# A change to a kernel

A Trainium2 kernel in Tile for eight cores. Each change is traced through the code before it is run; then its result is given, and at the end why.

## The inputs

From the reference program:

~~~python
D_MODEL = 1024
BATCH = 1
SEQ = 1024
DEPTH = 1
MIX_WIDTH = D_MODEL
ATTN_WIDTH = MIX_WIDTH // 2
RET_WIDTH = MIX_WIDTH - ATTN_WIDTH
HEAD_DIM = 64
N_Q_HEADS = ATTN_WIDTH // HEAD_DIM
N_KV_HEADS = 2
GQA_GROUP = N_Q_HEADS // N_KV_HEADS
WINDOW = 128
BLOCK = 128
RET_HEADS = 4
RET_DK = RET_WIDTH // RET_HEADS
RET_DV = RET_WIDTH // RET_HEADS
CHUNK = 128
D_FF = 4 * D_MODEL
EPS = 1e-6
NEG_INF = -1e30
IN_SPLITS = (ATTN_WIDTH, N_KV_HEADS * HEAD_DIM, N_KV_HEADS * HEAD_DIM, RET_HEADS * RET_DK, RET_HEADS * RET_DK, RET_HEADS * RET_DV, RET_WIDTH)
IN_WIDTH = ATTN_WIDTH + 2 * N_KV_HEADS * HEAD_DIM + 2 * RET_HEADS * RET_DK + RET_HEADS * RET_DV + RET_WIDTH
kernel_name = 'hybrid_swa_sink_retention_adaln_block'
_drawn_inputs = setup_float32
def setup_float32(seed: int = 0) -> dict:
    key = jax.random.key(0)
    ks = jax.random.split(key, 14)
    f32 = jnp.float32
    def normal(k, shape, scale):
        return jax.random.normal(k, shape, f32) * scale
    return {
        'x': normal(ks[0], (BATCH, SEQ, D_MODEL), 1.0),
        'c': normal(ks[1], (BATCH, D_MODEL), 1.0),
        'norm1_g': 1.0 + normal(ks[2], (DEPTH, D_MODEL), 0.05),
        'norm2_g': 1.0 + normal(ks[3], (DEPTH, D_MODEL), 0.05),
        'w_ada': normal(ks[4], (DEPTH, D_MODEL, 6 * D_MODEL), 0.5 * D_MODEL ** -0.5),
        'b_ada': normal(ks[5], (DEPTH, 6 * D_MODEL), 0.02),
        'w_in': normal(ks[6], (DEPTH, D_MODEL, IN_WIDTH), D_MODEL ** -0.5),
        'q_norm_g': 1.0 + normal(ks[7], (DEPTH, HEAD_DIM), 0.05),
        'k_norm_g': 1.0 + normal(ks[8], (DEPTH, HEAD_DIM), 0.05),
        'sinks': normal(ks[9], (DEPTH, N_Q_HEADS), 0.5),
        'ret_norm_g': 1.0 + normal(ks[10], (DEPTH, RET_WIDTH), 0.05),
        'w_out': normal(ks[11], (DEPTH, MIX_WIDTH, D_MODEL), MIX_WIDTH ** -0.5),
        'w_mlp1': normal(ks[12], (DEPTH, D_MODEL, D_FF), D_MODEL ** -0.5),
        'w_mlp2': normal(ks[13], (DEPTH, D_FF, D_MODEL), D_FF ** -0.5),
    }
def setup_float32(seed=0):
    import zlib
    import numpy as np
    out = dict(_drawn_inputs(seed))
    spreads = {}
    factors = {'norm1_g': 3.787,
     'q_norm_g': 8.0,
     'k_norm_g': 8.0,
     'sinks': 200.0,
     'ret_norm_g': 7.364,
     'norm2_g': 8.0}
    for name, (base, spread) in spreads.items():
        noise = np.random.default_rng([zlib.crc32(name.encode()), seed]).standard_normal(out[name].shape)
        drawn = base * np.exp(spread * noise) if base else spread * noise
        out[name] = __import__('jax').numpy.asarray(drawn.astype(out[name].dtype))
    for name, factor in factors.items():
        out[name] = (out[name] * factor).astype(out[name].dtype)
    return out
def setup_inputs():
    return {k: jnp.asarray(v).astype(jnp.bfloat16) for k, v in setup_float32(0).items()}
~~~

## The kernel

This version passes the check below. Parts that the changes do not touch are left out, as marked.

~~~python
import numpy as np
import ml_dtypes
from concourse import bass, mybir
from concourse.libnrt import (
    PhysicalAddress,
    get_dma_mask_from_physical,
    logical_to_physical_core_id,
)
from concourse.kernels.custom_comms.operand import DstId, remote_transfer
BF = mybir.dt.bfloat16
F32 = mybir.dt.float32
ACT = mybir.ActivationFunctionType
OP = mybir.AluOpType
AX = mybir.AxisListType
P = 128
D = 1024
# ... lines 17 to 27 left out
def _tables():
    q = np.arange(P)[:, None]
    k = np.arange(2 * P)[None, :]
    dist = q + P - k
    dist_t = np.where((dist >= 0) & (dist < P), dist, 1e35).astype(np.float32)
    j = np.arange(P)[:, None]
# ... lines 34 to 42 stand in the diff
    for r in range(8):
        pair, c = divmod(r, 2)
        for b in range(2):
            n = 2 * pair + b
            for h in range(2):
                lg = np.log1p(-np.exp2(-5.0 - (2 * c + h)))
                cf[r, :, b * 2 + h] = P ** -0.5 * np.exp(-lg * (P * n + pos + 1))
                cf[r, :, 4 + b * 2 + h] = np.exp(lg * (P * n + pos + 1))
                cf[r, :, 12 + b * 2 + h] = np.exp(2.0 * lg * (P * n + pos + 1))
        for hh in range(4):
            cf[r, :, 8 + hh] = -np.exp2(-(4.0 * c + hh + 1))
    packed = np.ascontiguousarray(cb.astype(ml_dtypes.bfloat16)).view(np.float32)
    return eye, np.concatenate([packed, cf.astype(np.float32)], axis=2)
# ... lines 56 to 69 left out
def kernel(tc, ins, outs):
# ... lines 71 to 76 left out
    def send(cc, plan, engines=(mybir.EngineType.Pool,), extra=None, local=None, settle=()):
        for arm in tc.SwitchCoreId(list(engines), n=n_arms):
# ... lines 79 to 82 left out
            for dst_rank, n_eng, src, dst, sem in plan(r):
                pd = logical_to_physical_core_id(base + dst_rank, arm.node_id_4 & 1, trn_type="TRN2")
                routes.append((get_dma_mask_from_physical(arm.pa.phys, pd), pd, n_eng, src, dst, sem))
            routes.sort(key=lambda route: bin(route[0]).count("1"))
            for reach, pd, n_eng, src, dst, sem in routes:
# ... lines 88 to 93 left out
                transfers.append(
                    remote_transfer(
# ... lines 96 to 98 left out
                        src=src,
                        dst=dst,
# ... lines 101 to 104 left out
            elif transfers:
                cc.remote_dma_fused(transfers, local_sem=local)
                if settle:
                    n_open, sources = settle
                    cc.wait_inc(local, n_open * bin(taken).count("1"), acquire_for_writing=sources, block_collective=True)
# ... lines 110 to 118 left out
    ):
        def sb(name, shape, dt=BF):
            return one.tile(list(shape), dt, name=name)
        def ps_mm():
            return pmm.tile([P, 512], F32, name="mm")
        def ps_sc():
            return psc.tile([P, 512], F32, name="sc")
        def ps_tp():
            return ptp.tile([P, 8, P], BF, name="tp")
        def ps_oo():
            return poo.tile([P, 512], F32, name="oo")
        ada1_r = sb("ada1_r", [P, 9, 16], F32)
# ... lines 131 to 145 stand in the diff
        c_sb = sb("c_sb", [P, 1])
        nc.scalar.dma_start(out=c_sb[:], in_=ins["c"].rearrange("o p -> p o"))
        eye = sb("eye", [P, P])
        nc.scalar.dma_start(out=eye[:], in_=eye_d[:, :])
        ap1 = sb("ap1", [P, 2048])
        for q in range(2):
            nc.sync.dma_start(out=ap1[:, q * 1024 : (q + 1) * 1024], in_=ins["w_ada"][0, :, q * 1024 : (q + 1) * 1024])
        nc.sync.dma_start(out=x_sb[:, 1, :], in_=ins["x"][0, P : 2 * P, :])
        v1 = sb("v1", [56, P])
# ... lines 155 to 161 stand in the diff
        wa = win[:, 0:3072].rearrange("p (t c) -> p t c", t=8)
        wk = win[:, 3072:7168].rearrange("p (t c) -> p t c", t=8)
        wq = win[:, 7168:9216].rearrange("p (t c) -> p t c", t=8)
        wg = win[:, 9216:11264].rearrange("p (t c) -> p t c", t=8)
        w_in = ins["w_in"][0].rearrange("(t p) c -> p t c", p=P)
        for t in range(0, 8, 4):
            for lo, col in ((256, 512), (320, 640)):
                nc.sync.dma_start(
                    out=wa[:, t : t + 4, lo : lo + 64], in_=w_in[:, t : t + 4, bass.ds(core_s * 64 + col, 64)]
# ... lines 171 to 179 stand in the diff
            nc.sync.dma_start(out=wk[:, t : t + 2, 0:256], in_=w_in[:, t : t + 2, bass.ds(core_s * 256 + 1280, 256)])
            nc.sync.dma_start(out=wk[:, t : t + 2, 256:512], in_=w_in[:, t : t + 2, bass.ds(core_s * 256 + 1792, 256)])
        ap2 = sb("aslot", [P, 4096])
        for q in range(8):
            nc.sync.dma_start(out=ap2[:, q * 512 : (q + 1) * 512], in_=ins["w_ada"][0, :, 2048 + q * 512 : 2560 + q * 512])
        for t in range(0, 8, 2):
            nc.sync.dma_start(out=wq[:, t : t + 2, :], in_=w_in[:, t : t + 2, bass.ds(core_s * 256 + 768, 256)])
        for t in range(0, 8, 2):
            nc.sync.dma_start(out=wg[:, t : t + 2, :], in_=w_in[:, t : t + 2, bass.ds(core_s * 256 + 2304, 256)])
        wo = sb("wo", [P, 8, D])
        for g in range(4):
            half = core_s if g < 2 else 1 - core_s
            w_out = ins["w_out"][0, bass.ds(half * 256 + 512 * (g % 2), 256), :].rearrange("(t p) c -> p t c", p=P)
            for t in range(2):
                for hf in range(2):
# ... lines 195 to 202 stand in the diff
            for t in range(0, 8, 2):
                nc.sync.dma_start(out=w1[:, t : t + 2, f : f + 256], in_=w1_d[:, t : t + 2, f : f + 256])
        w2_d = ins["w_mlp2"][0].rearrange("(t p) c -> p t c", p=P)
        w2a = sb("w2a", [P, 16, 512])
        ident = eye[:]
# ... lines 208 to 213 stand in the diff
        nc.vector.memset(zeros[:], 0.0)
        eps_t = sb("eps_t", [P, 1], F32)
        nc.vector.memset(eps_t[:], EPS)
        b44 = sb("b44", [P, 1], F32)
        nc.vector.memset(b44[:], 44.0)
        one_t = sb("one_t", [P, 1], F32)
        nc.vector.memset(one_t[:], 1.0)
# ... lines 221 to 225 left out
        def rstd(dst, src, n):
            _n[0] += 1
            tmp = one.tile(list(dst.shape), F32, name=f"lnv{_n[0]}")
            nc.scalar.activation(out=tmp[:], in_=src, func=ACT.Ln, bias=eps_t[: dst.shape[0], :], scale=1.0 / n)
# ... lines 230 to 247 stand in the diff
            ss1 = sb("ss1", [P, 2], F32)
            rs1 = sb("rs1", [P, 2], F32)
            sp1 = sb("sp1", [P, 4], F32)
            def x_square(b):
                junk = two.tile([P, D], BF, name="junk")
                nc.scalar.activation(
                    out=junk[:, 0:512], in_=x_sb[:, b, 0:512], func=ACT.Square, accum_out=sp1[:, 2 * b : 2 * b + 1]
                )
                nc.vector.scalar_tensor_tensor(
                    out=junk[:, 512:1024], in0=x_sb[:, b, 512:1024], scalar=1.0, in1=x_sb[:, b, 512:1024],
# ... lines 258 to 265 left out
            def x_transpose(b):
                dg = two.tile([P, P], BF, name="dg")
                nc.vector.tensor_scalar(out=dg[:], in0=ident, scalar1=rs1[:, b : b + 1], scalar2=None, op0=OP.mult)
                pxs = []
                for hf in range(2):
                    px = ps_sc()
# ... lines 272 to 278 left out
            def x_copy(b, pxs):
                for hf in range(2):
                    dst = hx[:, hf * 4 : hf * 4 + 4, b, :]
                    src = pxs[hf][:].rearrange("p (j r) -> p j r", j=4)
# ... lines 283 to 301 left out
            inc = cc.remote_dma_broadcast_einops(
                ada1_r[:, 0:8, :], ada1_s[:], remote_sem=s_ada1, repeat="R p f -> S p R f"
            )
            cc.wait_inc(s_ada1, inc, acquire=[ada1_r[:, 0:8, :]])
            v1t = sb("v1t", [P, 56], F32)
            tp = ps_tp()
# ... lines 308 to 344 left out
            for b in range(2):
                for t in range(8):
                    if b == 1 and t < 4:
                        nc.scalar.activation(
                            out=h[:, t, b, :], in_=hx[:, t, b, :], func=ACT.Identity,
                            scale=g1[:, t : t + 1], bias=ada1[:, t : t + 1],
# ... lines 351 to 363 left out
            v2t = sb("v2t", [P, 12], F32)
# ... lines 365 to 377 left out
                sq = two.tile([P, 5, 64], F32, name="sq")
# ... lines 379 to 421 left out
            scs, prs, pts, mxs, dens = {}, {}, {}, {}, {}
            def att_scores(b):
# ... lines 424 to 427 left out
                for g in range(2):
                    sc = ps_sc() if b else ps_mm()
# ... lines 430 to 446 left out
            def att_exp(b):
# ... lines 448 to 451 left out
                prs[b] = two.tile([P, 4, 256], BF, name="pr")
# ... lines 453 to 455 left out
                for hh in range(4):
                    nc.scalar.activation(
# ... lines 458 to 460 left out
                        bias=nm[:, hh : hh + 1],
                        accum_out=den[:, hh : hh + 1],
# ... lines 463 to 465 left out
            def att_transpose(b, act=False):
                tp = ps_tp()
                for hh in range(4):
                    for kb in range(2):
                        nc.tensor.transpose(tp[:, hh * 2 + kb, :], prs[b][:, hh, kb * P : (kb + 1) * P], ident)
                pts[b] = two.tile([P, 8, P], BF, name="pt")
                if act:
                    nc.scalar.copy(out=pts[b][:], in_=tp[:])
                else:
                    nc.vector.tensor_copy(out=pts[b][:], in_=tp[:])
            def att_den(b):
                den, es = dens[b]
                nc.vector.tensor_tensor(out=den[:], in0=den[:], in1=es[:], op=OP.add)
                nc.vector.reciprocal(out=den[:], in_=den[:])
            pos = {}
            def att_values(b):
                if not pos:
                    pos[0] = ps_oo()
                prev = halo if b == 0 else kv_own[0]
                po = pos[0][:, b * 256 : (b + 1) * 256]
                for hh in range(4):
                    for kb in range(2):
                        nc.tensor.matmul(
                            po[:, hh * 64 : hh * 64 + 64],
                            lhsT=pts[b][:, hh * 2 + kb, :],
                            rhs=(prev if kb == 0 else kv_own[b])[:, 256:320],
                            start=kb == 0,
                            stop=kb == 1,
                        )
            def att_norm(b):
                po = pos[0][:, b * 256 : (b + 1) * 256]
                ao = two.tile([P, 4, 64], BF, name="ao")
                nc.vector.tensor_tensor(
                    out=ao[:],
                    in0=po.rearrange("p (h d) -> p h d", d=64),
                    in1=dens[b][0][:].unsqueeze(2).broadcast_to([P, 4, 64]),
# ... lines 502 to 519 stand in the diff
                    nc.tensor.matmul(pa[:, s : s + 1], lhsT=ap2[:, s * P : (s + 1) * P], rhs=cact[:], start=True, stop=True)
                nc.vector.tensor_copy(out=ada2_s[:], in_=pa[:, 0:32])
                inc = cc.remote_dma_broadcast_einops(
# ... lines 523 to 552 stand in the diff
                        nc.tensor.matmul(o, lhsT=st[:, hh, 0:128], rhs=vv[:, 0, v_h], start=True, stop=False)
                    else:
                        nc.tensor.matmul(o, lhsT=st[:, hh, 128:256], rhs=vv[:, 0, v_h], start=True, stop=False)
# ... lines 556 to 586 stand in the diff
            nc.vector.scalar_tensor_tensor(
                out=qkg[:], in0=v2t[:, 8:9], scalar=0.125, in1=v2t[:, 9:10], op0=OP.mult, op1=OP.mult
# ... lines 589 to 601 left out
            cc.wait_inc(s_halo, 8, acquire=[halo[:]])
# ... lines 603 to 635 left out
            cc.wait_inc(s_u, 16, acquire=[u_r[:]])
            ret_q(0)
            tp = ps_tp()
            for hh in range(2):
                for b in range(2):
                    nc.tensor.transpose(tp[:, hh * 2 + b, :], kk[:, b, hh * P : (hh + 1) * P], ident)
            ret_q(1)
            att_exp(1)
            att_max(0)
# ... lines 645 to 846 stand in the diff
                    settle=(len(pieces), [t[:] for t in ys]) if i == len(pieces) - 1 else (),
                )
~~~

## The check

Each version is built for the chip and then run in the instruction-level simulator with its race detector on. The run must end, and the outputs must be finite and agree with the reference within bounds. A version can fail by a data race, a semaphore race, a deadlock, NaN or inf, wrong values, a read of memory that it has not written, or a refusal by the build. The simulator fills memory that was never written with NaN and refuses most reads of bytes that still belong to an earlier tile. Tile gives a tile its slot at its first write; tiles of one tag take their slots in the order in which the code first writes them, while other ready work may be reordered; a deadlock over slots is found when the kernel is built. The race detector takes semaphore waits and drains, with what follows from them, as order. Queue order serves between TensorE's matmuls and transposes, except in the row-tile case below; on another engine it does not order a compute instruction's write after an earlier compute instruction's read, whatever the distance. It also counts as data races, when nothing orders them, two engines on one PSUM bank and 32-partition quadrant, reads included; two matmuls from different row tiles of one tiling mode into one bank and quadrant; and two Pool instructions in which different Q7 cores both read or both write the same 16 partitions, the cores being counted from each operand's start partition. A wait on an engine's compute instruction covers its earlier compute instructions. Most reads of SBUF or PSUM bytes last written under another tensor's name are refused, padding included.

## Change 1, to the kernel above

~~~diff
--- before.py
+++ after.py
@@ -34,9 +34,9 @@
     i = np.arange(P)[None, :]
     tri = (i >= j).astype(np.float32)
     first = np.full((P, P), 1e35, np.float32)
-    cb = np.zeros((8, P, 6 * P), np.float32)
+    cb = np.zeros((8, P, 7 * P), np.float32)
     for r in range(8):
-        cb[r] = np.concatenate([first if r < 2 else dist_t[:, :P], dist_t, tri, np.ones((P, P), np.float32), tri], axis=1)
+        cb[r] = np.concatenate([first if r < 2 else dist_t[:, :P], dist_t, tri, np.ones((P, P), np.float32), tri, np.roll(np.eye(P, dtype=np.float32), 64 * (r % 2), axis=0)], axis=1)
     eye = np.eye(P, dtype=np.float32).astype(ml_dtypes.bfloat16)
     cf = np.zeros((8, P, 16), np.float64)
     pos = np.arange(P)
@@ -131,15 +131,14 @@
         ada2_r = sb("ada2_r", [P, 9, 32], F32)
         halo = sb("halo", [P, 320])
         u_r = sb("u_r", [P, 4, 256])
-        ma_r = sb("ma_r", [P, 2, P])
-        mr_r = sb("mr_r", [P, 2, P])
-        h2_peer = sb("h2_peer", [P, 8, P])
+        ma_r = [sb(f"ma_r{b}", [P, 2, 64]) for b in range(2)]
+        mr_r = [sb(f"mr_r{b}", [P, 2, 64]) for b in range(2)]
+        h2_r = [sb(f"h2_r{b}", [P, 8, 64]) for b in range(2)]
+        x1_r = [sb(f"x1_r{b}", [P, 4, 64]) for b in range(2)]
         pb_r = [sb(f"pb_r{i}", [P, 512]) for i in range(2)]
-        pieces = [(0, 256), (256, 256), (512, 256), (768, 192), (960, 64)]
-        y_last = sb("y_last", [P, 7, 256])
-        y_r = [sb(f"y_r{i}", [P, 7, n])[:] for i, (_, n) in enumerate(pieces[:3])]
-        y_r += [y_last[:, :, lo - 768 : lo - 768 + n] for lo, n in pieces[3:]]
-        shared = [ada1_r, ada2_r, halo, u_r, ma_r, mr_r, h2_peer, *pb_r, *y_r[:3], y_last]
+        pieces = [(1, 0, 256), (1, 256, 256), (0, 0, 256), (0, 256, 192), (0, 448, 64)]
+        y_r = [sb(f"y_r{i}", [P, 8, 256]) for i in range(4)]
+        shared = [ada1_r, ada2_r, halo, u_r, *ma_r, *mr_r, *h2_r, *x1_r, *pb_r, *y_r]
         nc.scalar.preload_act_table_set("natural_log_exp_and_others")
         x_sb = sb("x_sb", [P, 2, D])
         nc.sync.dma_start(out=x_sb[:, 0, :], in_=ins["x"][0, 0:P, :])
@@ -155,7 +154,6 @@
         nc.scalar.dma_start(out=v1[0:48, :], in_=ins["b_ada"].rearrange("o (r p) -> (o r) p", p=P))
         nc.scalar.dma_start(out=v1[48:56, :], in_=ins["norm1_g"].rearrange("o (r p) -> (o r) p", p=P))
         core_s = nc.sync.partition_id() % 2
-        core_e = nc.tensor.partition_id() % 2
         pid_p = nc.gpsimd.partition_id()
         core_p = pid_p % 2
         win = sb("wslot", [P, 11264])
@@ -171,9 +169,9 @@
                 )
             for u in (t, t + 2):
                 nc.sync.dma_start(out=wa[:, u : u + 2, 0:256], in_=w_in[:, u : u + 2, bass.ds(core_s * 256, 256)])
-        tab = sb("tab", [P, 400], F32)
-        cb = tab[:, 0:384].bitcast(BF)
-        cf = tab[:, 384:400]
+        tab = sb("tab", [P, 464], F32)
+        cb = tab[:, 0:448].bitcast(BF)
+        cf = tab[:, 448:464]
         v2 = sb("v2", [12, P])
         snk = sb("snk", [P, 4])
         for t in range(0, 8, 2):
@@ -195,8 +193,6 @@
                     nc.sync.dma_start(
                         out=wo[:, 2 * g + t, hf * 512 : hf * 512 + 512], in_=w_out[:, t, hf * 512 : hf * 512 + 512]
                     )
-        x_own = sb("x_own", [P, D])
-        nc.sync.dma_start(out=x_own[:], in_=ins["x"][0, bass.ds(core_s * 128, 128), :])
         w1 = sb("w1", [P, 8, 2048])
         w1_d = ins["w_mlp1"][0].rearrange("(t p) c -> p t c", p=P)
         for f in range(0, 2048, 256):
@@ -208,6 +204,7 @@
         dist0 = cb[:, 0:512].rearrange("p (a k) -> p a k", a=2)[:, :, 0:128]
         dist1 = cb[:, 128:384].rearrange("p (a k) -> p a k", a=2)
         mask3 = cb[:, 384:768]
+        perm = cb[:, 768:896]
         ones_sq = sb("ones_sq", [P, P])
         nc.vector.memset(ones_sq[:], 1.0)
         zeros = sb("zeros", [P, 512])
@@ -230,18 +227,18 @@
             nc.scalar.activation(out=dst, in_=tmp[:], func=ACT.Exp, scale=-0.5)
         eng = mybir.EngineType
         with (
-            tc.collective(replica_groups=[list(range(8))], shared_outs=[s[:] for s in shared], sems=15) as cc,
+            tc.collective(replica_groups=[list(range(8))], shared_outs=[s[:] for s in shared], sems=17) as cc,
             tc.manual_schedule(engines={eng.PE, eng.Activation, eng.DVE, eng.Pool}),
         ):
-            (s_ada1, s_ada2, s_halo, s_u, s_ma, s_mr, s_h2, s_l0, s_l1, s_pb0, s_pb1, *s_y) = cc.sems
+            (s_ada1, s_ada2, s_halo, s_u, s_ma, s_mr, s_m0, s_h2a, s_h2b, s_l0, s_l1, s_pb0, s_pb1, *s_y) = cc.sems
             def warm(n, width=512, pool=ps_oo):
                 w = pool()
                 if pool is ps_tp:
                     w = w[:].rearrange("p a b -> p (a b)").bitcast(F32)
                 for _ in range(n):
                     nc.tensor.matmul(w[:, 0:width], lhsT=ones_sq[:], rhs=zeros[:, 0:width], start=True, stop=True)
-            mixa = sb("mixa", [P, 2, 2, P])
-            mixr = [sb(f"mixr{t}", [P, 2, P]) for t in range(2)]
+            mixa = [sb(f"mixa{b}", [P, 2, P]) for b in range(2)]
+            mixr = [sb(f"mixr{b}", [P, 2, P]) for b in range(2)]
             warm(8)
             hx = sb("hx", [P, 8, 2, P])
             h = sb("h", [P, 8, 2, P])
@@ -502,18 +499,30 @@
                     op=OP.mult,
                 )
                 prs[b] = ao
+            def ps_tf():
+                return ps_tp()[:].rearrange("p a b -> p (a b)").bitcast(F32)
             def att_out(b):
-                tp = ps_tp()
+                px = ps_tf()
                 for t in range(2):
-                    nc.tensor.transpose(tp[:, t, :], prs[b][:, 2 * t : 2 * t + 2, :].rearrange("p a d -> p (a d)"), ident)
-                nc.scalar.copy(
-                    out=mixa[:, b, :, :], in_=tp[:, 0:2, :]
-                )
+                    nc.tensor.matmul(
+                        px[:, t * P : (t + 1) * P],
+                        lhsT=prs[b][:, 2 * t : 2 * t + 2, :].rearrange("p a d -> p (a d)"),
+                        rhs=perm, start=True, stop=True,
+                    )
+                nc.scalar.copy(out=mixa[b][:].rearrange("p t r -> p (t r)"), in_=px[:, 0:256])
+            xts = [sb(f"xt{b}", [P, 512]) for b in range(2)]
+            def x_flip(b):
+                px = ps_tf()
+                for t in range(8):
+                    nc.tensor.matmul(
+                        px[:, t * 64 : t * 64 + 64], lhsT=x_sb[:, b, t * P : (t + 1) * P], rhs=perm[:, 0:64], start=True, stop=True
+                    )
+                return px
             rq = sb("rq", [P, 2, 256])
             ada2_s = sb("ada2_s", [P, 32], F32)
             ada2 = sb("ada2", [P, 32], F32)
-            gate = sb("gate", [P, 4, 512])
-            gd = sb("gd", [P, 16, P])
+            gate = sb("gate", [P, 512])
+            gd = sb("gd", [P, 4, P])
             def ada2_send():
                 pa = ps_tp()[:].rearrange("p a b -> p (a b)").bitcast(F32)
                 for s in range(32):
@@ -523,30 +532,15 @@
                     ada2_r[:, 0:8, :], ada2_s[:], remote_sem=s_ada2, repeat="R p f -> S p R f"
                 )
                 cc.wait_inc(s_ada2, inc, acquire=[ada2_r[:, 0:8, :]])
-            def gate_diag(engine, i):
-                for j in range(4):
-                    col = (i // 2) * 24 + (i % 2) * 4 + j
-                    engine.tensor_scalar(
-                        out=gd[:, i * 4 + j, :], in0=ident, scalar1=ada2[:, col : col + 1], scalar2=None, op0=OP.mult
-                    )
-            def gate_matmul(i):
-                pg = (ps_mm() if i < 2 else ps_tp())[:]
-                if i >= 2:
-                    pg = pg.rearrange("p a b -> p (a b)").bitcast(F32)
-                nc.tensor.matmul(
-                    pg, lhsT=ones_sq[:], rhs=gd[:, i * 4 : i * 4 + 4, :].rearrange("p j c -> p (j c)"), start=True, stop=True
-                )
-                return pg
-            def gate_rows(i):
-                nc.scalar.copy(out=gate[:, i, :], in_=gate_matmul(i))
             st = sb("st", [P, 2, 384])
-            gm = sb("gm", [P, 512], F32)
-            ge = sb("ge", [P, 512], F32)
-            sil = sb("sil", [P, 512], F32)
-            mvs, ros = {}, {}
+            gm = [sb(f"gm{b}", [P, 256], F32) for b in range(2)]
+            ge = [sb(f"ge{b}", [P, 256], F32) for b in range(2)]
+            sil = [sb(f"sil{b}", [P, 256], F32) for b in range(2)]
+            po_ret = {}
             def ret_mm(b):
+                po_ret[b] = ps_mm()
                 for hh in range(2):
-                    o = po_ret[:, (2 * b + hh) * P : (2 * b + hh + 1) * P]
+                    o = po_ret[b][:, hh * P : (hh + 1) * P]
                     q_b = rq[:, hh, b * P : (b + 1) * P]
                     v_h = slice(hh * P, (hh + 1) * P)
                     if b == 0:
@@ -556,31 +550,85 @@
                         nc.tensor.matmul(o, lhsT=st[:, hh, 256:384], rhs=vv[:, 1, v_h], start=False, stop=False)
                     for p in range(4):
                         nc.tensor.matmul(o, lhsT=q_b, rhs=u_r[:, p, v_h], start=False, stop=p == 3)
-            mv = sb("mv", [P, 4, 2], F32)
-            rr = sb("rr", [P, 4], F32)
-            def ret_norm():
-                bst = sb("bst", [P, 4, 6], F32)
-                for i in range(4):
-                    nc.vector.bn_stats(out=bst[:, i, :], in_=po_ret[:, i * P : (i + 1) * P])
-                for i in range(4):
+            rr = [sb(f"rr{b}", [P, 2], F32) for b in range(2)]
+            def ret_norm(b):
+                bst = sb(f"bst{b}", [P, 2, 6], F32)
+                mv = sb(f"mv{b}", [P, 2, 2], F32)
+                for i in range(2):
+                    nc.vector.bn_stats(out=bst[:, i, :], in_=po_ret[b][:, i * P : (i + 1) * P])
+                for i in range(2):
                     nc.vector.bn_aggr(out=mv[:, i, :], in_=bst[:, i, :])
-                var = sb("var", [P, 4], F32)
-                nc.vector.tensor_tensor(out=var[:], in0=mv[:, :, 1], in1=cf[:, 12:16], op=OP.mult)
-                rstd(rr[:], var[:], 1.0)
-            ro = sb("ro", [P, 512])
-            rd = sb("rd", [P, 4, P])
-            def ret_out(t):
-                px = ps_tp()[:].rearrange("p a b -> p (a b)").bitcast(F32)
-                for b in range(2):
-                    i = 2 * b + t
+                var = sb(f"var{b}", [P, 2], F32)
+                nc.vector.tensor_tensor(out=var[:], in0=mv[:, :, 1], in1=cf[:, 12 + 2 * b : 14 + 2 * b], op=OP.mult)
+                rstd(rr[b][:], var[:], 1.0)
+            ro = [sb(f"ro{b}", [P, 256]) for b in range(2)]
+            rd = [sb(f"rd{b}", [P, 2, P]) for b in range(2)]
+            def ret_gate(b):
+                nc.vector.scalar_tensor_tensor(
+                    out=sil[b][:], in0=gm[b][:], scalar=-44.0, in1=ge[b][:], op0=OP.add, op1=OP.mult
+                )
+            def ret_mix(b):
+                nc.vector.tensor_tensor(out=ro[b][:], in0=po_ret[b][:, 0:256], in1=sil[b][:], op=OP.mult)
+                nc.vector.tensor_tensor(out=rr[b][:], in0=rr[b][:], in1=cf[:, 4 + 2 * b : 6 + 2 * b], op=OP.mult)
+                nc.vector.tensor_scalar(out=rd[b][:, 0, :], in0=perm, scalar1=rr[b][:, 0:1], scalar2=None, op0=OP.mult)
+                nc.scalar.mul(out=rd[b][:, 1, :], in_=perm, mul=rr[b][:, 1:2])
+            def ret_out(b):
+                px = ps_tf()
+                for t in range(2):
                     nc.tensor.matmul(
-                        px[:, b * P : (b + 1) * P], lhsT=ro[:, i * P : (i + 1) * P], rhs=rd[:, i, :], start=True, stop=True
-                    )
-                dst = mixr[t][:].rearrange("p b r -> p (b r)")
-                if t == 0:
-                    nc.vector.tensor_scalar(out=dst, in0=px[:, 0:256], scalar1=v2t[:, 10:11], scalar2=None, op0=OP.mult)
-                else:
-                    nc.scalar.mul(out=dst, in_=px[:, 0:256], mul=v2t[:, 11:12])
+                        px[:, t * P : (t + 1) * P], lhsT=ro[b][:, t * P : (t + 1) * P], rhs=rd[b][:, t, :], start=True, stop=True
+                    )
+                nc.vector.tensor_tensor(
+                    out=mixr[b][:], in0=px[:, 0:256].rearrange("p (t r) -> p t r", t=2),
+                    in1=v2t[:, 10:12].unsqueeze(2).broadcast_to([P, 2, P]), op=OP.mult,
+                )
+            pps, x1t, h2 = {}, {}, {}
+            def project(b, src, k0):
+                if b not in pps:
+                    pps[b] = ps_sc()
+                pp = pps[b]
+                for k in range(2):
+                    for o in range(8):
+                        nc.tensor.matmul(
+                            pp[:, o * 64 : o * 64 + 64], lhsT=wo[:, k0 + k, o * P : (o + 1) * P], rhs=src[:, k, 0:64],
+                            start=k0 + k == 0 and o == 0, stop=k0 + k == 7,
+                        )
+            def residual(b):
+                tg = sb(f"tg{b}", [P, 512])
+                nc.vector.tensor_tensor(
+                    out=tg[:].rearrange("p (o r) -> p o r", o=8), in0=pps[b][:].rearrange("p (o r) -> p o r", o=8),
+                    in1=ada2[:, 0:8].unsqueeze(2).broadcast_to([P, 8, 64]), op=OP.mult,
+                )
+                x1t[b] = sb(f"x1t{b}", [P, 512])
+                nc.vector.tensor_tensor(out=x1t[b][:], in0=tg[:], in1=xts[b][:], op=OP.add)
+                sq = sb(f"sq{b}", [P, 512])
+                nc.vector.tensor_tensor(out=sq[:], in0=x1t[b][:], in1=x1t[b][:], op=OP.mult)
+                return sq
+            def row_sums(sq):
+                pq = ps_tf()
+                for t in range(8):
+                    nc.tensor.matmul(pq[:, 0:64], lhsT=ones_sq[:], rhs=sq[:, t * 64 : t * 64 + 64], start=t == 0, stop=t == 7)
+                return pq
+            def norm2(b, pq):
+                rs = sb(f"rs{b}", [P, 64])
+                rstd(rs[:], pq[:, 0:64], D)
+                hn = sb(f"hn{b}", [P, 8, 64])
+                nc.vector.tensor_tensor(
+                    out=hn[:], in0=x1t[b][:].rearrange("p (o r) -> p o r", o=8),
+                    in1=rs[:].unsqueeze(1).broadcast_to([P, 8, 64]), op=OP.mult,
+                )
+                h2[b] = sb(f"h2{b}", [P, 8, 64])
+                for t in range(8):
+                    if t % 3 < 2:
+                        nc.vector.tensor_scalar(
+                            out=h2[b][:, t, :], in0=hn[:, t, :], scalar1=g2[:, t : t + 1],
+                            scalar2=ada2[:, 8 + t : 9 + t], op0=OP.mult, op1=OP.add,
+                        )
+                    else:
+                        nc.scalar.activation(
+                            out=h2[b][:, t, :], in_=hn[:, t, :], func=ACT.Identity,
+                            scale=g2[:, t : t + 1], bias=ada2[:, 8 + t : 9 + t],
+                        )
             qk_square(0)
             qk_scale(0)
             nc.vector.tensor_copy(out=v2t[:], in_=tp2[:, 0, 0:12])
@@ -645,202 +693,220 @@
             nc.vector.tensor_copy(out=kt[:].rearrange("p h j -> p (h j)"), in_=tp[:, 0:4, :].rearrange("p a j -> p (a j)"))
             att_exp(0)
             nc.vector.tensor_copy(out=rq[:].rearrange("p h r -> p (h r)"), in_=prq[:])
-            nc.vector.tensor_reduce(out=ada2[:], in_=ada2_r[:].rearrange("p r s -> p s r"), axis=AX.X, op=OP.add)
             g2 = sb("g2", [P, 8], F32)
-            for i in range(2):
-                gate_diag(nc.gpsimd, i)
-            prg = ps_sc()
-            def ret_gates(b):
-                for t in range(8):
-                    nc.tensor.matmul(
-                        prg[:, b * 256 : (b + 1) * 256], lhsT=h[:, t, b, :], rhs=wg[:, t, :], start=t == 0, stop=t == 7
-                    )
-            ret_gates(0)
+            prg = {}
+            def ret_gates(b, lo, hi):
+                if lo == 0:
+                    prg[b] = ps_sc()
+                for t in range(lo, hi):
+                    nc.tensor.matmul(prg[b][:, 0:256], lhsT=h[:, t, b, :], rhs=wg[:, t, :], start=t == 0, stop=t == 7)
+            def gate_act(b):
+                nc.scalar.activation(out=gm[b][:], in_=prg[b][:, 0:256], func=ACT.Relu, bias=b44[:])
+                nc.scalar.activation(out=ge[b][:], in_=gm[b][:], func=ACT.Exp, scale=-1.0, bias=b44[:])
+                nc.scalar.activation(out=ge[b][:], in_=ge[b][:], func=ACT.Ln, bias=one_t[:])
+                nc.scalar.activation(out=ge[b][:], in_=ge[b][:], func=ACT.Exp, scale=-1.0)
+            att_transpose(1)
+            att_den(1)
+            ret_gates(1, 0, 4)
             for hh in range(2):
-                sc = ps_tp()[:].rearrange("p a b -> p (a b)").bitcast(F32)
+                sc = ps_tf()
                 nc.tensor.matmul(sc[:, 0:256], lhsT=kt[:, hh, 0:128], rhs=rq[:, hh, :], start=True, stop=True)
                 nc.tensor.matmul(sc[:, 256:384], lhsT=kt[:, hh, 128:256], rhs=rq[:, hh, 128:256], start=True, stop=True)
                 nc.vector.tensor_tensor(out=st[:, hh, :], in0=sc[:, 0:384], in1=mask3, op=OP.mult)
-            ret_gates(1)
-            nc.scalar.activation(out=gm[:], in_=prg[:], func=ACT.Relu, bias=b44[:])
-            nc.scalar.activation(out=ge[:], in_=gm[:], func=ACT.Exp, scale=-1.0, bias=b44[:])
-            nc.scalar.activation(out=ge[:], in_=ge[:], func=ACT.Ln, bias=one_t[:])
-            nc.scalar.activation(out=ge[:], in_=ge[:], func=ACT.Exp, scale=-1.0)
-            att_den(1)
+            ret_gates(1, 4, 8)
+            gate_act(1)
+            att_values(1)
+            att_norm(1)
+            ret_gates(0, 0, 4)
+            ret_mm(1)
+            ret_gates(0, 4, 8)
+            att_out(1)
+            send(cc, lambda r: [(r ^ 1, 16, mixa[1][:, :, 64:128], ma_r[1][:], s_ma)], local=s_l0)
+            cc.wait_inc(s_ma, 16, acquire=[ma_r[1][:]])
             att_den(0)
-            att_transpose(1)
-            po_ret = ps_sc()
+            ret_norm(1)
+            ret_gate(1)
+            att_transpose(0, act=True)
+            ret_mix(1)
             ret_mm(0)
-            ret_mm(1)
-            att_transpose(0, act=True)
-            ret_norm()
-            att_values(1)
-            gate_psum = [gate_matmul(i) for i in range(2)]
-            att_norm(1)
-            nc.vector.scalar_tensor_tensor(
-                out=sil[:], in0=gm[:], scalar=-44.0, in1=ge[:], op0=OP.add, op1=OP.mult
-            )
-            att_out(1)
+            px = x_flip(1)
+            gate_act(0)
+            ret_out(1)
+            send(cc, lambda r: [(r ^ 1, 16, mixr[1][:, :, 64:128], mr_r[1][:], s_mr)], local=s_l0)
+            cc.wait_inc(s_mr, 16, acquire=[mr_r[1][:]])
+            nc.scalar.copy(out=xts[1][:], in_=px[:, 0:512])
+            nc.vector.tensor_reduce(out=ada2[:], in_=ada2_r[:].rearrange("p r s -> p s r"), axis=AX.X, op=OP.add)
             att_values(0)
-            nc.vector.tensor_tensor(out=rr[:], in0=rr[:], in1=cf[:, 4:8], op=OP.mult)
+            ret_norm(0)
             att_norm(0)
-            nc.vector.tensor_tensor(out=ro[:], in0=po_ret[:], in1=sil[:], op=OP.mult)
-            for i in (0, 2):
-                nc.vector.tensor_scalar(out=rd[:, i, :], in0=ident, scalar1=rr[:, i : i + 1], scalar2=None, op0=OP.mult)
-            for i in (1, 3):
-                nc.scalar.mul(out=rd[:, i, :], in_=ident, mul=rr[:, i : i + 1])
+            ret_gate(0)
+            project(1, mixa[1], 0)
+            project(1, mixr[1], 2)
             att_out(0)
-            for i in range(2):
-                nc.scalar.copy(out=gate[:, i, :], in_=gate_psum[i])
-            send(cc, lambda r: [(r ^ 1, 16, mixa[:, (r + 1) % 2, :, :], ma_r[:], s_ma)], local=s_l0)
-            cc.wait_inc(s_ma, 16, acquire=[ma_r[:]])
-            warm(1)
+            ret_mix(0)
+            px = x_flip(0)
             ret_out(0)
-            ret_out(1)
+            nc.scalar.copy(out=xts[0][:], in_=px[:, 0:512])
             send(
                 cc,
-                lambda r: [(r ^ 1, 8, mixr[t][:, (r + 1) % 2, :], mr_r[:, t, :], s_mr) for t in range(2)],
+                lambda r: [
+                    (r ^ 1, 8, mixa[0][:, :, 64:128], ma_r[0][:], s_m0),
+                    (r ^ 1, 8, mixr[0][:, :, 64:128], mr_r[0][:], s_m0),
+                ],
                 local=s_l0,
-                settle=(2, [mixa[:], mixr[0][:], mixr[1][:]]),
             )
-            cc.wait_inc(s_mr, 16, acquire=[mr_r[:]])
-            for i in range(2, 4):
-                gate_diag(nc.gpsimd, i)
-            tos = [sb(f"to{i}", [P, 512]) for i in range(2)]
-            pws = [ps_sc(), ps_mm()]
-            for i, src in enumerate(
-                [mixa[:, bass.ds(core_e, 1), t, :].rearrange("p o r -> p (o r)") for t in range(2)]
-                + [mixr[t][:, bass.ds(core_e, 1), :].rearrange("p o r -> p (o r)") for t in range(2)]
-                + [ma_r[:, t, :] for t in range(2)]
-            ):
-                for hf in range(2):
-                    nc.tensor.matmul(
-                        pws[hf][:], lhsT=src, rhs=wo[:, i, hf * 512 : hf * 512 + 512], start=i == 0, stop=False
-                    )
-                if i == 3:
-                    fx = [ps_mm() for _ in range(2)]
-                    for hf in range(2):
-                        nc.tensor.matmul(
-                            fx[hf][:], lhsT=ident, rhs=x_own[:, hf * 512 : hf * 512 + 512], start=True, stop=False
-                        )
-            for hf in range(2):
-                for t in range(2):
-                    nc.tensor.matmul(
-                        pws[hf][:], lhsT=mr_r[:, t, :], rhs=wo[:, 6 + t, hf * 512 : hf * 512 + 512], start=False, stop=t == 1
-                    )
-            ss2 = sb("ss2", [P, 3], F32)
-            x1b = sb("x1b", [P, 2, 512])
-            x1 = sb("x1", [P, 2, 512], F32)
+            cc.wait_inc(s_m0, 16, acquire=[ma_r[0][:], mr_r[0][:]])
+            project(1, ma_r[1], 4)
+            project(1, mr_r[1], 6)
             nc.vector.tensor_tensor(out=g2[:], in0=ada2[:, 16:24], in1=v2t[:, 0:8], op=OP.mult)
-            for hf in range(2):
-                nc.vector.tensor_tensor(out=tos[hf][:], in0=pws[hf][:], in1=gate[:, hf, :], op=OP.mult)
-                nc.tensor.matmul(fx[hf][:], lhsT=ident, rhs=tos[hf][:], start=False, stop=True)
-            junk = two.tile([P, D], BF, name="junk")
-            nc.vector.tensor_copy(out=x1b[:, 0, 0:256], in_=fx[0][:, 0:256])
-            nc.vector.scalar_tensor_tensor(
-                out=junk[:, 0:256], in0=x1b[:, 0, 0:256], scalar=1.0, in1=x1b[:, 0, 0:256],
-                op0=OP.mult, op1=OP.mult, accum_out=ss2[:, 0:1],
-            )
-            nc.scalar.activation(out=junk[:, 256:512], in_=fx[0][:, 256:512], func=ACT.Square, accum_out=ss2[:, 2:3])
-            nc.scalar.activation(out=junk[:, 512:1024], in_=fx[1][:], func=ACT.Square, accum_out=ss2[:, 1:2])
-            warm(8)
-            nc.vector.tensor_copy(out=x1b[:, 0, 256:512], in_=fx[0][:, 256:512])
-            nc.vector.scalar_tensor_tensor(
-                out=ss2[:, 0:1], in0=ss2[:, 0:1], scalar=ss2[:, 1:2], in1=ss2[:, 2:3], op0=OP.add, op1=OP.add
-            )
-            nc.vector.tensor_copy(out=x1b[:, 1, :], in_=fx[1][:])
-            rs2 = sb("rs2", [P, 1], F32)
-            rstd(rs2[:], ss2[:, 0:1], D)
-            dg = two.tile([P, P], BF, name="dg")
-            nc.vector.tensor_scalar(out=dg[:], in0=ident, scalar1=rs2[:], scalar2=None, op0=OP.mult)
-            nc.vector.tensor_copy(out=x1[:, 0, :], in_=fx[0][:])
-            nc.scalar.copy(out=x1[:, 1, :], in_=fx[1][:])
-            h2 = sb("h2", [P, 8, P])
-            for hf in range(2):
-                px = ps_tp()[:].rearrange("p a b -> p (a b)").bitcast(F32)
-                for j in range(4):
-                    t = hf * 4 + j
-                    nc.tensor.matmul(
-                        px[:, j * P : (j + 1) * P], lhsT=x1b[:, hf, j * P : (j + 1) * P], rhs=dg[:], start=True, stop=True
-                    )
-                for j in range(4):
-                    t = hf * 4 + j
-                    if hf == 0:
-                        nc.vector.tensor_scalar(
-                            out=h2[:, t, :], in0=px[:, j * P : (j + 1) * P], scalar1=g2[:, t : t + 1],
-                            scalar2=ada2[:, 8 + t : 9 + t], op0=OP.mult, op1=OP.add,
-                        )
-                    else:
-                        nc.scalar.activation(
-                            out=h2[:, t, :], in_=px[:, j * P : (j + 1) * P], func=ACT.Identity,
-                            scale=g2[:, t : t + 1], bias=ada2[:, 8 + t : 9 + t],
-                        )
-            send(cc, lambda r: [(r ^ 1, 16, h2[:].rearrange("p t r -> p (t r)"), h2_peer[:].rearrange("p t r -> p (t r)"), s_h2)])
-            cc.wait_inc(s_h2, 16, acquire=[h2_peer[:]])
+            sq1 = residual(1)
+            project(0, mixa[0], 0)
+            project(0, mixr[0], 2)
+            pq1 = row_sums(sq1)
+            norm2(1, pq1)
+            flat = lambda a: a[:].rearrange("p t r -> p (t r)")
+            send(cc, lambda r: [(r ^ 1, 16, flat(h2[1]), flat(h2_r[1]), s_h2a)], local=s_l0)
+            cc.wait_inc(s_h2a, 16, acquire=[h2_r[1][:]])
+            project(0, ma_r[0], 4)
+            project(0, mr_r[0], 6)
+            sq0 = residual(0)
             w2s = sb("wslot", [P, 11264])
             w2 = [w2a, w2s[:, 0:8192].rearrange("p (t c) -> p t c", t=16)]
+            gt_all = sb("aslot", [P, 4096])
+            gts = [gt_all[:, i * 2048 : (i + 1) * 2048].rearrange("p (f r) -> p f r", f=16) for i in range(2)]
+            def mlp1(b, half, f):
+                hsrc = (h2 if half == 0 else h2_r)[b]
+                pm = ps_mm()
+                for k in range(4):
+                    for i in range(8):
+                        t = (0, 1, 3, 4, 6, 7, 2, 5)[i]
+                        nc.tensor.matmul(
+                            pm[:, k * 64 : k * 64 + 64],
+                            lhsT=w1[:, t, (f + k) * P : (f + k + 1) * P],
+                            rhs=hsrc[:, t, :],
+                            start=i == 0,
+                            stop=i == 7,
+                        )
+                rl = two.tile([P, 4, 64], F32, name="rl")
+                nc.scalar.activation(
+                    out=rl[:].rearrange("p f r -> p (f r)"), in_=pm[:, 0:256], func=ACT.Relu
+                )
+                nc.vector.tensor_tensor(
+                    out=gts[b][:, f : f + 4, half * 64 : half * 64 + 64], in0=rl[:], in1=rl[:], op=OP.mult
+                )
+            x1f = [sb(f"x1f{b}", [P, 4, P]) for b in range(2)]
+            x1n = [sb(f"x1n{b}", [P, 512]) for b in range(2)]
+            def x1_back(b):
+                px = ps_tf()
+                for t in range(4):
+                    nc.tensor.matmul(px[:, t * P : (t + 1) * P], lhsT=x1f[b][:, t, :], rhs=ident, start=True, stop=True)
+                nc.scalar.copy(out=x1n[b][:], in_=px[:, 0:512])
+            mlp1(1, 0, 0)
+            pq0 = row_sums(sq0)
+            norm2(0, pq0)
+            send(
+                cc,
+                lambda r: [
+                    (r ^ 1, 8, flat(h2[0]), flat(h2_r[0]), s_h2b),
+                    *[
+                        (r ^ 1, 4, x1t[b][:, (1 - r % 2) * 256 : (2 - r % 2) * 256], flat(x1_r[b]), s_h2b)
+                        for b in range(2)
+                    ],
+                ],
+                local=s_l0,
+                settle=(5, [mixa[0][:], mixa[1][:], mixr[0][:], mixr[1][:], h2[0][:], h2[1][:], x1t[0][:], x1t[1][:]]),
+            )
+            cc.wait_inc(s_h2b, 16, acquire=[h2_r[0][:], x1_r[0][:], x1_r[1][:]])
             nc.vector.memset(w2a[:, 0, 0:1], 0.0)
             for t in range(0, 16):
-                nc.sync.dma_start(out=w2a[:, t, :], in_=w2_d[:, t, 0:512])
+                nc.sync.dma_start(out=w2a[:, t, :], in_=w2_d[:, t, bass.ds(512 - core_s * 512, 512)])
             for t in range(0, 16):
-                nc.sync.dma_start(out=w2[1][:, t, :], in_=w2_d[:, t, 512:1024])
-            gt_own = sb("aslot", [P, 4096])
-            gts = [gt_own[:, i * 2048 : (i + 1) * 2048].rearrange("p (f r) -> p f r", f=16) for i in range(2)]
-            for blk, hsrc in ((0, h2), (1, h2_peer)):
-                for f in range(0, 16, 2):
-                    if blk == 0 and f in (8, 12):
-                        gate_rows(2 + (f == 12))
-                    pm = ps_mm()
-                    for k in range(2):
-                        for i, t in enumerate((0, 4, 1, 5, 2, 6, 3, 7)):
-                            nc.tensor.matmul(
-                                pm[:, k * P : (k + 1) * P],
-                                lhsT=w1[:, t, (f + k) * P : (f + k + 1) * P],
-                                rhs=hsrc[:, t, :],
-                                start=i == 0,
-                                stop=i == 7,
-                            )
-                    rl = two.tile([P, 256], F32, name="rl")
-                    nc.scalar.activation(out=rl[:], in_=pm[:, 0:256], func=ACT.Relu)
-                    nc.vector.tensor_tensor(
-                        out=gts[blk][:, f : f + 2, :].rearrange("p f r -> p (f r)"), in0=rl[:], in1=rl[:], op=OP.mult
-                    )
+                nc.sync.dma_start(out=w2[1][:, t, :], in_=w2_d[:, t, bass.ds(core_s * 512, 512)])
+            for j in range(4):
+                nc.gpsimd.tensor_scalar(
+                    out=gd[:, j, :], in0=ident, scalar1=ada2[:, bass.ds(core_p * 4 + 24 + j, 1)], scalar2=None, op0=OP.mult
+                )
+            for b in (1, 0):
+                nc.gpsimd.tensor_copy(
+                    out=x1f[b][:, :, 0:64],
+                    in_=x1t[b][:, bass.ds(core_p * 256, 256)].rearrange("p (t r) -> p t r", t=4),
+                )
+                nc.gpsimd.tensor_copy(out=x1f[b][:, :, 64:128], in_=x1_r[b][:])
+            for f in (4, 8, 12):
+                mlp1(1, 0, f)
+            for f in (0, 4, 8, 12):
+                mlp1(1, 1, f)
+            for f in (0, 4, 8, 12):
+                mlp1(0, 0, f)
+            for f in (0, 4):
+                mlp1(0, 1, f)
+            pg = ps_tf()
+            nc.tensor.matmul(pg, lhsT=ones_sq[:], rhs=gd[:].rearrange("p j c -> p (j c)"), start=True, stop=True)
+            nc.scalar.copy(out=gate[:], in_=pg)
+            for f in (8, 12):
+                mlp1(0, 1, f)
+                x1_back(1 if f == 8 else 0)
             sems_pb = (s_pb0, s_pb1)
             pbs = [sb(f"pb{i}", [P, 512]) for i in range(2)]
-            for hf in range(2):
+            for b in (1, 0):
                 pm = ps_mm()
                 for f in range(16):
-                    nc.tensor.matmul(pm[:], lhsT=gts[1][:, f, :], rhs=w2[hf][:, f, :], start=f == 0, stop=f == 15)
-                nc.scalar.copy(out=pbs[hf][:], in_=pm[:])
-                send(cc, lambda r, hf=hf: [(r ^ 1, 16, pbs[hf][:], pb_r[hf][:], sems_pb[hf])])
-                cc.wait_inc(sems_pb[hf], 16, acquire=[pb_r[hf][:]])
+                    nc.tensor.matmul(pm[:], lhsT=gts[b][:, f, :], rhs=w2[0][:, f, :], start=f == 0, stop=f == 15)
+                nc.scalar.copy(out=pbs[b][:], in_=pm[:])
+                send(
+                    cc,
+                    lambda r, b=b: [
+                        (r ^ 1, 8, pbs[b][k * 64 : k * 64 + 64, :], pb_r[b][64 - k * 64 : 128 - k * 64, :], sems_pb[b])
+                        for k in range(2)
+                    ],
+                )
+                cc.wait_inc(sems_pb[b], 16, acquire=[pb_r[b][:]])
             ys = []
-            out_v = out[0].rearrange("(r p) d -> p r d", p=P)
-            for i, (lo, n) in enumerate(pieces):
-                hf, off = divmod(lo, 512)
+            out_v = out[0].rearrange("(p b r) (c d) -> p b r c d", p=4, b=2, c=2)
+            for i, (b, lo, n) in enumerate(pieces):
                 pm = ps_mm()
                 for f in range(16):
                     nc.tensor.matmul(
-                        pm[:, 0:n], lhsT=gts[0][:, f, :], rhs=w2[hf][:, f, off : off + n], start=f == 0, stop=False
-                    )
-                nc.tensor.matmul(pm[:, 0:n], lhsT=ident, rhs=pb_r[hf][:, off : off + n], start=False, stop=True)
-                t2 = two.tile([P, 512], F32, name="t2")
-                nc.vector.tensor_tensor(out=t2[:, 0:n], in0=pm[:, 0:n], in1=gate[:, 2 + hf, off : off + n], op=OP.mult)
+                        pm[:, 0:n], lhsT=gts[b][:, f, :], rhs=w2[1][:, f, lo : lo + n], start=f == 0, stop=False
+                    )
+                nc.tensor.matmul(pm[:, 0:n], lhsT=ident, rhs=pb_r[b][:, lo : lo + n], start=False, stop=True)
+                t2 = two.tile([P, 256], F32, name="t2")
+                nc.vector.tensor_tensor(out=t2[:, 0:n], in0=pm[:, 0:n], in1=gate[:, lo : lo + n], op=OP.mult)
+                slot = min(i, 3)
                 if i < 4:
                     yt = sb(f"y{i}", [P, 256])
                     ys.append(yt)
-                y = yt[:, 0:n] if i < 4 else yt[:, lo - 768 : lo - 768 + n]
-                nc.vector.tensor_tensor(out=y, in0=t2[:, 0:n], in1=x1[:, hf, off : off + n], op=OP.add)
-                def store(r, i=i, lo=lo, n=n, yt=yt):
+                off = lo % 256
+                y = yt[:, off : off + n]
+                nc.vector.tensor_tensor(out=y, in0=t2[:, 0:n], in1=x1n[b][:, lo : lo + n], op=OP.add)
+                def store(r, i=i, b=b, slot=slot, col=lo - off, yt=yt):
                     if r == 0 and i != 3:
-                        lo = min(lo, 768)
-                        nc.scalar.dma_start(out=out_v[:, 0, lo : lo + 256], in_=yt[:])
-                        src = y_r[i][:] if i < 3 else y_last[:]
-                        cc.wait_inc(s_y[min(i, 3)], (16 * 3 + 8 * 4) * (2 if i == 4 else 1), acquire=[src])
-                        nc.sync.dma_start(out=out_v[:, 1:8, lo : lo + 256], in_=src)
+                        nc.scalar.dma_start(out=out_v[0, b, :, 0, col : col + 256], in_=yt[:])
+                        cc.wait_inc(s_y[slot], (16 * 3 + 8 * 4) * (2 if i == 4 else 1), acquire=[y_r[slot][:]])
+                        got = y_r[slot][:].rearrange("p (q c) d -> p q c d", c=2)
+                        nc.sync.dma_start(
+                            out=out_v[:, b, :, 1, col : col + 256].rearrange("q r d -> r q d"), in_=got[:, :, 1, :]
+                        )
+                        nc.scalar.dma_start(
+                            out=out_v[1:4, b, :, 0, col : col + 256].rearrange("q r d -> r q d"), in_=got[:, 1:4, 0, :]
+                        )
+                def plan(r, i=i, y=y, yt=yt, slot=slot, off=off, n=n):
+                    if r == 0:
+                        return []
+                    dst = y_r[slot][:, r, off : off + n]
+                    n_eng = 16 if r < 4 else 8
+                    if r % 2 == 0:
+                        return [(0, n_eng, y, dst, s_y[slot])]
+                    return [
+                        (
+                            0, n_eng // 2, yt[k * 64 : k * 64 + 64, off : off + n],
+                            y_r[slot][64 - k * 64 : 128 - k * 64, r, off : off + n], s_y[slot],
+                        )
+                        for k in range(2)
+                    ]
                 send(
                     cc,
-                    lambda r, i=i, y=y: [(0, 16 if r < 4 else 8, y, y_r[i][:, r - 1, :], s_y[min(i, 3)])] if r else [],
+                    plan,
                     engines=(mybir.EngineType.Pool, mybir.EngineType.SP, mybir.EngineType.Activation),
                     extra=store,
                     local=s_l1,
~~~

### Trace

1. Inventory, in diff order.
   - `_tables`: `cb` grows to 7·128 columns; the new block is `np.roll(eye, 64*(r%2), axis=0)`.
   - Shared buffers: `ma_r`, `mr_r`, `h2_r` and `x1_r` are per block; `y_r` is four of `[P, 8, 256]`; `pieces` is reordered.
   - `core_e` and `x_own` go; `tab` is 464 wide; `perm` is new.
   - 17 semaphores; `mixa` and `mixr` are per block.
   - `att_out`, `x_flip`, `ret_*`, `project`, `residual`, `row_sums` and `norm2` are rewritten over the tags `tp`, `mm`, `sc`.
   - The main sequence is rewritten: five sends on `s_l0`, `mlp1` in 64-row halves, `x1_back`, split `pb` sends, new stores.

2. Table widths: 7·128 bf16 is 448 fp32 and 16 more make 464. `cb = tab[:, 0:448].bitcast(BF)` has 896 columns and `perm = cb[:, 768:896]` is the last block. `mask3` keeps 384:768. The lines that load `tab` are left out.

3. Row order. For odd r, `perm[i, j]` is 1 where i = j+64 mod 128, so output column j takes row j+64. Columns 0:64 are then the core's own rows and 64:128 the peer's. `mixa[1][:, :, 64:128]` therefore carries just the rows that the peer owns. In `ret_out`, `rd` scales `perm` by `rr` on the contraction partition, the original row, as `ro` needs. `x_flip` uses `perm[:, 0:64]`, so `xts` has the own rows.

4. Semaphore count. The tuple names 13 before `*s_y`, leaving four of 17; `slot = min(i, 3)` uses 0 to 3. Increments: `s_ma` 16, `s_mr` 16, `s_m0` 8+8, `s_h2a` 16, `s_h2b` 8+4+4, each `s_pb` 8+8; every wait is 16. `s_y` gets 3·16+4·8 = 80 per piece; slot 3 gets two pieces, and the wait at i=4 is 160.

5. Does `settle=(5, ...)` count correctly? The old code had two sends on `s_l0` (one with one route, one with two) and settled 2 times the engines taken, so calls are counted. The new calls are ma, mr, m0, h2a, h2b: five, each on 16 engines. The final y settle stays at five; odd ranks take 8+8 or 4+4 engines, the same totals. Count agrees.

6. PSUM accumulation in `project`. Only `k0 + k == 0 and o == 0` has start. The Trainium skill's PSUM page says such a matmul clears the bits of its whole bank over the written quadrants, so o=1..7 overwrite at k=0 and add afterwards. For block 1 the calls come with k0 = 0, 2, 4, 6, and the matmuls of block 0 go to another tile. No second start reaches either bank. In `ret_mm`, hh=0 is closed before hh=1 clears bits; data stays.

7. Slots under the fixed engine order. The old code held `pws[1]` and both `fx` live, so `mm` has at least three slots if that built; `po_ret[1]` and `po_ret[0]` need at most two. For `sc`, could `pps[1]` block? `gate_act(1)` reads `prg[1]` early and `gate_act(0)` reads `prg[0]` before `project(0, ...)`. Two slots suffice. For `tp`: `x_flip(1)` is held while `ret_out(1)` takes the other slot, freed by the earlier ACT copy in `att_transpose(0, act=True)`. The copy to `xts[1]` stands before `att_out(0)`. `x_flip(0)` takes the slot freed by the copy to `xts[1]` or the one that DVE frees in `ret_out(1)`, and `ret_out(0)` the one freed by `att_out(0)`'s copy. No engine waits on its own later work.

8. Reused tags. `sb(f"rs{b}")` with b=1 gives the name "rs1", already used by `rs1 = sb("rs1", [P, 2], F32)`. Could this hang or alias? One tag shares a slot sized to the larger tile; the old tile's printed reader is `dg` in `x_transpose`, long before `norm2(1)`. The new tile is written in all 64 columns by `rstd` before its read. Nothing stale is read there. `gt_all` and `w2s` reuse `aslot` and `wslot` after `ada2_send` and `ret_gates(0, 4, 8)`, the last printed readers.

9. Layout of the MLP. `residual` multiplies by `ada2[:, 0:8]` over o, matching the feature-on-partition form and the old gate columns 0..7. `row_sums` sums 8 chunks through ones, giving each row's sum on all partitions. `mlp1` tile order (0,1,3,4,6,7,2,5) covers all eight; four groups of 64 fit a bank and close in turn. `gts[b]` has own rows at 0:64 and the peer's at 64:128.

10. Column halves. `w2[0]` loads columns from `512 - core_s * 512`, the peer's half, and `w2[1]` the own half. `pbs` rows k·64 go to `64 - k * 64` on the peer, which is the right swap. `x1t` columns `(1 - r % 2) * 256` are the peer's four feature blocks, received as `x1_r`; `x1f` puts own rows first. `gd` uses ada2 column `core_p * 4 + 24 + j`, the own gate half. All three agree.

11. Are the dynamic operands on Pool legal? `x1t[b][:, bass.ds(core_p * 256, 256)]` resembles the removed dynamic PE slice. `scalar1=ada2[:, bass.ds(core_p * 4 + 24 + j, 1)]` places a register offset in a pointer scalar. The Trainium skill does not say whether that field takes one. No printed line refuses it; it stays a risk. Both are SBUF operands, and all Pool operands start at partition 0.

12. Output. `y_r[slot][:, 0]` is never written, yet the stores read `got[:, :, 1, :]` (ranks 1,3,5,7) and `got[:, 1:4, 0, :]` (2,4,6), so slot 0 is not read. Rank 0 stores `yt` itself. For pieces 3 and 4, off is 0 and 192, filling 256 columns of `yt` before the i=4 store; `col` is 256. Odd ranks send the halves swapped, restoring natural rows. `out_v` has 4·2·128 rows.

13. Space: removed `x_own`, `tos`, `x1b`, `x1`, most of `gate` and `gd` and half of `t2` roughly balance `xts`, `tg`, `x1t`, `sq`, `hn`, `x1f`, `x1n` and the larger `y_r`. The total cannot be formed.

14. Precision: x1 is now kept in bf16 in `x1t` and `x1n`, where it was fp32, and `rs` and `hn` round too. These are relative errors near 2^-9; the bounds are not printed. PSUM sums stay fp32.

15. Weighing: no race, count or layout error was found. The riskiest new access is the register-indexed `scalar1` on Pool, which no printed line settles; next come the bf16 roundings. Among the data paths the riskiest is the unwritten `y_r[:, 0]`, closed by `got[:, 1:4, 0, :]`. The forecast is a pass.

Verdict before the run: it passes the check (chance of passing: 69 in 100).

### Result

The version was refused by the build.

~~~text
AssertionError: expected contiguous dims after the partition dim: ap=[[256, 128], [128, 2], [1, 64]]
~~~

## Why change 1 failed

Another version passed the same check. Against the failing version:

~~~diff
--- before.py
+++ after.py
@@ -237,8 +237,8 @@
                     w = w[:].rearrange("p a b -> p (a b)").bitcast(F32)
                 for _ in range(n):
                     nc.tensor.matmul(w[:, 0:width], lhsT=ones_sq[:], rhs=zeros[:, 0:width], start=True, stop=True)
-            mixa = [sb(f"mixa{b}", [P, 2, P]) for b in range(2)]
-            mixr = [sb(f"mixr{b}", [P, 2, P]) for b in range(2)]
+            mixa = [sb(f"mixa{b}", [P, 2, 2, 64]) for b in range(2)]
+            mixr = [sb(f"mixr{b}", [P, 2, 2, 64]) for b in range(2)]
             warm(8)
             hx = sb("hx", [P, 8, 2, P])
             h = sb("h", [P, 8, 2, P])
@@ -509,7 +509,9 @@
                         lhsT=prs[b][:, 2 * t : 2 * t + 2, :].rearrange("p a d -> p (a d)"),
                         rhs=perm, start=True, stop=True,
                     )
-                nc.scalar.copy(out=mixa[b][:].rearrange("p t r -> p (t r)"), in_=px[:, 0:256])
+                nc.scalar.copy(
+                    out=mixa[b][:].rearrange("p s t r -> p t s r"), in_=px[:, 0:256].rearrange("p (t s r) -> p t s r", t=2, s=2)
+                )
             xts = [sb(f"xt{b}", [P, 512]) for b in range(2)]
             def x_flip(b):
                 px = ps_tf()
@@ -579,8 +581,9 @@
                         px[:, t * P : (t + 1) * P], lhsT=ro[b][:, t * P : (t + 1) * P], rhs=rd[b][:, t, :], start=True, stop=True
                     )
                 nc.vector.tensor_tensor(
-                    out=mixr[b][:], in0=px[:, 0:256].rearrange("p (t r) -> p t r", t=2),
-                    in1=v2t[:, 10:12].unsqueeze(2).broadcast_to([P, 2, P]), op=OP.mult,
+                    out=mixr[b][:].rearrange("p s t r -> p t s r"),
+                    in0=px[:, 0:256].rearrange("p (t s r) -> p t s r", t=2, s=2),
+                    in1=v2t[:, 10:12].unsqueeze(2).unsqueeze(3).broadcast_to([P, 2, 2, 64]), op=OP.mult,
                 )
             pps, x1t, h2 = {}, {}, {}
             def project(b, src, k0):
@@ -590,8 +593,8 @@
                 for k in range(2):
                     for o in range(8):
                         nc.tensor.matmul(
-                            pp[:, o * 64 : o * 64 + 64], lhsT=wo[:, k0 + k, o * P : (o + 1) * P], rhs=src[:, k, 0:64],
-                            start=k0 + k == 0 and o == 0, stop=k0 + k == 7,
+                            pp[:, o * 64 : o * 64 + 64], lhsT=wo[:, k0 + k, o * P : (o + 1) * P], rhs=src[:, k, :],
+                            start=k0 + k == 0 and o == 0, stop=k0 + k == 7 and o == 7,
                         )
             def residual(b):
                 tg = sb(f"tg{b}", [P, 512])
@@ -721,7 +724,7 @@
             ret_mm(1)
             ret_gates(0, 4, 8)
             att_out(1)
-            send(cc, lambda r: [(r ^ 1, 16, mixa[1][:, :, 64:128], ma_r[1][:], s_ma)], local=s_l0)
+            send(cc, lambda r: [(r ^ 1, 16, mixa[1][:, 1, :, :], ma_r[1][:], s_ma)], local=s_l0)
             cc.wait_inc(s_ma, 16, acquire=[ma_r[1][:]])
             att_den(0)
             ret_norm(1)
@@ -732,7 +735,7 @@
             px = x_flip(1)
             gate_act(0)
             ret_out(1)
-            send(cc, lambda r: [(r ^ 1, 16, mixr[1][:, :, 64:128], mr_r[1][:], s_mr)], local=s_l0)
+            send(cc, lambda r: [(r ^ 1, 16, mixr[1][:, 1, :, :], mr_r[1][:], s_mr)], local=s_l0)
             cc.wait_inc(s_mr, 16, acquire=[mr_r[1][:]])
             nc.scalar.copy(out=xts[1][:], in_=px[:, 0:512])
             nc.vector.tensor_reduce(out=ada2[:], in_=ada2_r[:].rearrange("p r s -> p s r"), axis=AX.X, op=OP.add)
@@ -740,8 +743,8 @@
             ret_norm(0)
             att_norm(0)
             ret_gate(0)
-            project(1, mixa[1], 0)
-            project(1, mixr[1], 2)
+            project(1, mixa[1][:, 0, :, :], 0)
+            project(1, mixr[1][:, 0, :, :], 2)
             att_out(0)
             ret_mix(0)
             px = x_flip(0)
@@ -750,25 +753,25 @@
             send(
                 cc,
                 lambda r: [
-                    (r ^ 1, 8, mixa[0][:, :, 64:128], ma_r[0][:], s_m0),
-                    (r ^ 1, 8, mixr[0][:, :, 64:128], mr_r[0][:], s_m0),
+                    (r ^ 1, 8, mixa[0][:, 1, :, :], ma_r[0][:], s_m0),
+                    (r ^ 1, 8, mixr[0][:, 1, :, :], mr_r[0][:], s_m0),
                 ],
                 local=s_l0,
             )
             cc.wait_inc(s_m0, 16, acquire=[ma_r[0][:], mr_r[0][:]])
-            project(1, ma_r[1], 4)
-            project(1, mr_r[1], 6)
+            project(1, ma_r[1][:], 4)
+            project(1, mr_r[1][:], 6)
             nc.vector.tensor_tensor(out=g2[:], in0=ada2[:, 16:24], in1=v2t[:, 0:8], op=OP.mult)
             sq1 = residual(1)
-            project(0, mixa[0], 0)
-            project(0, mixr[0], 2)
+            project(0, mixa[0][:, 0, :, :], 0)
+            project(0, mixr[0][:, 0, :, :], 2)
             pq1 = row_sums(sq1)
             norm2(1, pq1)
             flat = lambda a: a[:].rearrange("p t r -> p (t r)")
             send(cc, lambda r: [(r ^ 1, 16, flat(h2[1]), flat(h2_r[1]), s_h2a)], local=s_l0)
             cc.wait_inc(s_h2a, 16, acquire=[h2_r[1][:]])
-            project(0, ma_r[0], 4)
-            project(0, mr_r[0], 6)
+            project(0, ma_r[0][:], 4)
+            project(0, mr_r[0][:], 6)
             sq0 = residual(0)
             w2s = sb("wslot", [P, 11264])
             w2 = [w2a, w2s[:, 0:8192].rearrange("p (t c) -> p t c", t=16)]
~~~

The message prints the access pattern it refuses. `[[256, 128], [128, 2], [1, 64]]` is a tile of 256 elements per partition, from which two runs of 64 are taken 128 apart. With `mixa` and `mixr` allocated as `[P, 2, P]`, that is exactly `mixa[1][:, :, 64:128]`. The outer step of 128 would have to be 64 for the dims after the partition dim to be contiguous. The same pattern is the source in four remote transfers: `mixa[1]` and `mixr[1]` on their own, then `mixa[0]` and `mixr[0]` together. The first one built is likely the `s_ma` send. The message does not name it.

The deciding rule comes from the message: the dims after the partition dim must be contiguous. Among the printed operands only the sources of these four remote transfers have the refused pattern.

The kernel before the change sent `mixa[:, (r + 1) % 2, :, :]` from a `[P, 2, 2, P]` layout, which is one run of 256; the row block stood ahead of the tile index.

The repair allocates `[P, 2, 2, 64]` with the sender's half first, so `mixa[1][:, 1, :, :]` is `[64, 2], [1, 64]`, one run of 128. The copy in `att_out` and the multiply in `ret_out` write through `"p s t r -> p t s r"`, and `project` reads `src[:, k, :]` of the `0` half. This cures the refusal, for the sent bytes now really lie together.

On a chip. The build refuses this version, so no program exists and nothing reaches a chip.

The trace in hindsight. Step 3 quoted the faulty operand, `mixa[1][:, :, 64:128]`, and checked only which rows it carries; its strides were never written out. Step 5 then counted calls and engines of the same sends, and step 11 tested operand legality only for Pool's dynamic slices, so `remote_transfer` was assumed to take any access pattern. Step 15's clearing of the layout and its forecast of a pass rested on that and were wrong.

The printed code gave the hint. Every send printed before the change passes a source with one run per partition, for example `mixa[:, (r + 1) % 2, :, :]`, `mixr[t][:, (r + 1) % 2, :]`, flattened `h2`, `pbs[hf][:]`. The four new slices are the only printed sources with a gap, and their pattern can be computed from `[P, 2, P]`.

Step 15's riskiest access, the register-indexed `scalar1` on Pool, stands unchanged in the version that passed, so that worry was unfounded in this check. In `project`, step 6 looked at start flags only. The repair also narrows stop to `k0 + k == 7 and o == 7`; whether the old stop would have failed is not run.

To carry over. When a change slices a sub-range of an inner dim as the source of a remote transfer, write out its [step, count] pairs and check that the dims after the partition form one run; matching rows and semaphore counts do not show it.
